# A change to a kernel

A Trainium2 kernel in raw Bass. Each change is traced through the code before it is run; then its result is given, and at the end why.

## The inputs

From the reference program:

~~~python
D_MODEL = 1024
BATCH = 1
SEQ = 256
DEPTH = 2
HEAD_DIM = 64
MEM_DIM = D_MODEL // 4
MEM_HEADS = MEM_DIM // HEAD_DIM
MEM_LEN = 256
FOX_DIM = D_MODEL - MEM_DIM
FOX_HEADS = FOX_DIM // HEAD_DIM
CONV_DIM = D_MODEL - MEM_DIM
CONV_WIDTH = 31
Q_BLOCK = 128
D_FF = ((8 * D_MODEL // 3 + 127) // 128) * 128
N_EXPERTS = 8
TOP_K = 2
EXPERT_FF = 7 * D_MODEL // 2
EXPERT_BLOCK = 128
N_FOX = (DEPTH + 1) // 2
N_CONV = DEPTH // 2
EPS = 1e-6
NEG_INF = -1e30
DEPTH_2 = 1
CHUNK = 64
N_DIFF_HEADS = 4
N_SB_HEADS = 8
DIFF_WIDTH = N_DIFF_HEADS * 2 * HEAD_DIM
SB_WIDTH = N_SB_HEADS * HEAD_DIM
MIX_WIDTH = DIFF_WIDTH + SB_WIDTH
IN_WIDTH = 3 * MIX_WIDTH
D_FF_2 = 4 * D_MODEL
ROPE_THETA = 10000.0
NORM_EPS = 1e-6
N_MOD = 6
_drawn_inputs = setup_inputs
def setup_inputs(seed=0):
    out = dict(first_inputs(seed))
    for name, value in second_inputs(seed + 1).items():
        if name != "x":
            out[name + "_2"] = value
    return out
def setup_inputs(seed=0):
    import zlib
    import numpy as np
    out = dict(_drawn_inputs(seed))
    spreads = {}
    factors = {'norm_mix': 3.631,
     'norm_mem': 8.0,
     'g_mq': 8.0,
     'g_mk': 8.0,
     'fox_g_q': 8.0,
     'fox_g_k': 7.895,
     'conv_b_in': 3.987,
     'conv_dw_b': 3.052,
     'conv_ln_g': 4.541,
     'conv_ln_b': 5.178,
     'ada_b_2': 3.416,
     'mix_norm_g_2': 8.0,
     'lambda_q1_2': 8.0,
     'lambda_k1_2': 8.0,
     'lambda_k2_2': 8.0,
     'diff_subln_g_2': 158.892,
     'ffn_norm_g_2': 18.603,
     'final_norm_g_2': 23.795}
    for name, (base, spread) in spreads.items():
        noise = np.random.default_rng([zlib.crc32(name.encode()), seed]).standard_normal(out[name].shape)
        drawn = base * np.exp(spread * noise) if base else spread * noise
        out[name] = __import__('jax').numpy.asarray(drawn.astype(out[name].dtype))
    for name, factor in factors.items():
        out[name] = (out[name] * factor).astype(out[name].dtype)
    return out
~~~

## The kernel

This version passes the check below. Parts that the changes do not touch are left out, as marked.

~~~python
from contextlib import ExitStack
import numpy as np
import concourse.bass as bass
from concourse import mybir
F32 = mybir.dt.float32
F32R = mybir.dt.float32r
I32 = mybir.dt.int32
U32 = mybir.dt.uint32
ALU = mybir.AluOpType
ACT = mybir.ActivationFunctionType
AX_X = mybir.AxisListType.X
P = 128
D = 1024
KT = D // P
T = 256
TT = T // P
HD = 64
FOX_HEADS = 12
MEM_HEADS = 4
FOX = FOX_HEADS * HD
# ... lines 21 to 40 left out
E = 8
# ... lines 42 to 44 left out
EXTRA = 3
MAXBLK = E + EXTRA
# ... lines 47 to 52 left out
RAW = 6
# ... lines 54 to 100 left out
V_CB, V_DWB, V_LNG, V_LNB = 48, 60, 66, 72
V_MIX2, V_FFN2, V_FIN2 = 78, 86, 94
V_SUB, V_FGQ, V_FGK, V_GMQ, V_GMK, V_LQ, V_LK = 102, 103, 104, 105, 107, 109, 110
# ... lines 104 to 112 left out
ADA_UNITS = 6 * D // T
def ffn_order(n, ins, out):
    order = []
# ... lines 116 to 120 left out
def with_modulation(order):
    out, n = [], 0
    for name in order:
        out.append(name)
        if name[0] == "d" and n < ADA_UNITS:
            per = 3 if int(name[1:]) % 3 == 0 else 2
            out += [f"ada{j}" for j in range(n, n + per)]
            n += per
    assert n == ADA_UNITS
# ... lines 130 to 136 stand in the diff
           + ffn_order(FF2_CH, ("a",), "b"))
UNITS = UNITS_A + UNITS_B
# ... lines 139 to 145 stand in the diff
MOE_UNITS = len(MOE_ORDER)
assert MOE_UNITS % RAW == 0 and MOE_UNITS % SPL == 0
MOE_USES = {6: ["T0", "T2", "T4", "T6", "G1"], 7: ["T1", "T3", "T5", "G0"]}
MOE_BANK = {use: (b, len(uses), j) for b, uses in MOE_USES.items() for j, use in enumerate(uses)}
class Sessions:
    def __init__(self):
        self.fills, self.drains, self.at = [0] * 8, [0] * 8, {}
    def add(self, name, bank, own_signal=False, own_drain=False):
        assert name not in self.at, name
        self.at[name] = (bank, self.fills[bank] + 1, self.drains[bank])
        if not own_drain:
            self.drains[bank] += 1
        if not own_signal:
            self.fills[bank] += 1
def build(nc, x_dram, mem_dram, c_dram, cst_dram, cols_dram, main_dram, moe_dram, out):
    ctx = ExitStack()
    with ctx:
# ... lines 163 to 165 left out
        def sem(name):
            if name not in sems:
                sems[name] = ctx.enter_context(nc.semaphore(name))
            return sems[name]
# ... lines 170 to 177 left out
        big = sb("big", [P, 8192])
# ... lines 179 to 181 left out
        att_p = sb("att_p", [P, 3, 512])
        att_pT = sb("att_pT", [P, 2, 512])
# ... lines 184 to 187 left out
        nmx = sb("nmx", [P, 3, TT])
        ssum = sb("ssum", [P, 3, TT])
        rsum = sb("rsum", [P, 3, TT])
        gq8 = sb("gq8", [P, 3])
# ... lines 192 to 216 left out
        def cc(at, n=P):
# ... lines 218 to 222 left out
        def view(at, a, b, base=None):
            return (big if base is None else base)[:, at:at + a * b].rearrange("p (a b) -> p a b", a=a)
        qT = view(0, 8, T)
        kz = view(2048, 16, T)
        vv = view(6144, TT, 1024)
        mem0 = view(0, KT, T)
        x_sq = big[:, 6144:8192]
# ... lines 230 to 232 left out
        glu_gate = att_pT[:, 0, :].rearrange("p (a b) -> p a b", a=2)
        mem1 = view(3328, KT, T)
        q1 = view(4864, 2, T)
        mkz1 = view(5376, MEM_HEADS, T)
        mv1 = view(6400, TT, MEM)
        c_row = big[:, 6400:6400 + D]
        diag = view(6912, DIAG_RING, P)
# ... lines 240 to 246 stand in the diff
        sq4 = big[:, 5888:7936]
        sel = view(5120, TT, CAP)
        scat = big[:, 5376:5376 + T]
        last_sel = view(5632, TT, CAP)
        last_sel_b = view(4096, TT, CAP)
        sb_l = view(2048, 4, 3 * P)
        normed = view(0, KT, T, sqz)
        q_odd = view(0, FOX // P, T, sqz)
# ... lines 255 to 257 left out
        sg = att_p
# ... lines 259 to 261 left out
        sub_r = att_pT
        att_flat = flat(att_p)
# ... lines 264 to 270 left out
        x_rows = nc.dram_tensor("x_rows", (MAXBLK + 1, P, D), F32).ap()
        y_rows = nc.dram_tensor("y_rows", (MAXBLK + 1, P, D), F32).ap()
        x_by_row = x_rows.rearrange("a p f -> (a p) f")
        y_by_row = y_rows.rearrange("a p f -> (a p) f")
        S = Sessions()
        def product(name, b):
            S.add(name, b, own_signal=True)
        S.add("nsum0", 6)
        product("mk0", 0)
        S.add("nsum1", 7)
        S.add("lam", 5)
        product("mv0", 1)
# ... lines 283 to 298 stand in the diff
            maps.extend(kinds)
            return range(first, len(maps))
        fox_maps = add_maps([
            dict(kind="fox" if h < FOX_HEADS else "mem", head=h,
                 q=(q_odd if h % 2 and h < FOX_HEADS else qT)[:, h // 2, :], k=kz[:, h, :],
                 v=[vv[:, t, HD * h:HD * h + HD] for t in range(TT)], row=HD * (h % 2), m=HD, to=h // 2)
            for h in range(FOX_HEADS + MEM_HEADS)])
        mem_maps = add_maps([
            dict(kind="mem", head=h, q=q1[:, h // 2, :], k=mkz1[:, h, :],
                 v=[mv1[:, t, HD * h:HD * h + HD] for t in range(TT)], row=HD * (h % 2), m=HD, to=CT + h // 2)
            for h in range(MEM_HEADS)])
        diff_maps = add_maps([
            dict(kind="diff", head=m, q=qT[:, m // 2, :], k=kz[:, m, :],
                 v=[vv[:, t, P * (m // 2):P * (m // 2) + P] for t in range(TT)], row=0, m=P, to=m // 2)
            for m in range(8)])
        T_LAG, PV_LAG = 3, 4
        MEM_STEPS = MEM_HEADS + PV_LAG
        FOX_SPLITS = {2: ("fv0",), 5: ("fv1",), 7: ("fv2",), 10: ("fo0",), 14: ("fo1",), 18: ("fo2",)}
        MEM_SPLITS = {4: "ci4", 5: "ci2", 6: "ci5"}
        DVE_MEM_SPLITS = {5: "ci4", 7: "ci2"}
        DIFF_SPLITS = {9: "sv0", 10: "sv1"}
        def add_attention(rng, turned=(2, 3), out=(4, 5)):
            n, a0 = len(rng), rng[0]
            for i in range(n + PV_LAG):
                if i < n:
                    S.add(f"sc{a0 + i}", (a0 + i) % 2)
                if 0 <= i - T_LAG < n:
                    S.add(f"pT{a0 + i - T_LAG}", turned[(a0 + i) % len(turned)])
                if 0 <= i - PV_LAG < n and (i - PV_LAG) % 2 == 0:
                    g = (a0 + i - PV_LAG) // 2
                    S.add(f"pv{g}", out[g % len(out)], own_signal=True)
        add_attention(fox_maps, (2,), (3,))
        for j in range(4):
            product(f"fo{j}", 4 + j)
        S.add("nsum2", 3)
        for c in range(FF0_CH):
            product(f"g{c}", 2 * c % 3)
            product(f"u{c}", (2 * c + 1) % 3)
        for j in range(4):
            product(f"down0_{j}", 4 + j)
        product("mk1", 1)
        S.add("nsum3", 4)
        product("mv1", 2)
# ... lines 342 to 400 left out
        def bank(name):
            return ps[:, S.at[name][0], :]
# ... lines 403 to 406 left out
        def wait_filled(eng, name):
            b, k, _ = S.at[name]
            eng.wait_ge(sem(f"filled{b}"), k)
# ... lines 410 to 414 left out
        def drained(name):
            return sem(f"drained{S.at[name][0]}")
# ... lines 417 to 425 left out
        SPLIT_STREAM = {name: s for s, name in enumerate(("mem0", "x", "ffn0", "mem1", "mix1", "mix2", "ffn2"))}
# ... lines 427 to 430 left out
        POOL_TILES = {"mem0": 0, "x": 5, "ffn0": 0, "mem1": KT, "mix1": 0, "mix2": 0, "ffn2": 0}
        def wait_lo(eng, name, k=None):
            before = list(POOL_TILES)[:SPLIT_STREAM[name]]
# ... lines 434 to 436 left out
            if mine < KT and (k is None or k >= mine):
                eng.wait_ge(sem("norm_lo_dve"), KT * len(before) - by_pool + (KT if k is None else k + 1) - mine)
        block = ctx.enter_context(nc.Block())
        @block.sync
        def _(sp):
            def load(n, nb=None):
                if n >= RAW:
                    before = UNITS[n - RAW]
                    if before not in POS:
                        sp.wait_ge(sem("ada_done"), int(before[3:]) + 1)
                    elif n >= U0 + RAW or n < U0:
                        sp.wait_ge(sem("lo_ready"), past_moe(POS[before] + 1, nb))
                    else:
                        sp.wait_ge(sem("lo_ready"), past_moe(POS0 + n - U0 - RAW + 1, nb))
                src = main_dram[n:n + 1, :, :].rearrange("a p f -> p (a f)")
                sp.dma_start(raw[:, n % RAW, :], src).then_inc(sem(f"ring_loaded{n % RAW}"), 16)
            def load_expert(j, e):
                s = (U0 + j) % RAW
                src = moe_dram[e, j:j + 1, :, :].rearrange("a b p f -> p (a b f)")
                sp.dma_start(raw[:, s, :], src).then_inc(sem(f"ring_loaded{s}"), 16)
            load(0)
            sp.dma_start(flat(mem0), mem_dram).then_inc(sem("ld_mem"), 16)
# ... lines 459 to 472 stand in the diff
                sp.wait_ge(sem("lo_ready"), POS0 + j - RAW + 1)
                load_expert(j, slice(0, 1))
                if j == 20:
                    sp.wait_ge(sem("x_scattered"), 16 * 2 * TT)
                    sp.dma_start(x_blk, x_rows[1:2, :, :].rearrange("a p f -> p (a f)")).then_inc(sem("x_loaded"), 16)
            sp.wait_ge(sem("moe_plan"), 2)
            nb = sp.value_load(nbt[0:1, 0:1], min_val=E, max_val=MAXBLK)
            last = sp.value_load(nbt[0:1, 1:2], min_val=E - 1, max_val=MAXBLK - 1)
            with sp.Fori(0, last) as i:
                e = sp.value_load(etab[0:1, bass.ds(i + 1, 1)], min_val=0, max_val=E - 1)
                for j in range(MOE_UNITS):
                    sp.wait_ge(sem("lo_ready"), i * MOE_UNITS + POS0 + MOE_UNITS + j - RAW + 1)
                    load_expert(j, bass.ds(e, 1))
                    if j == 12:
                        sp.wait_ge(sem("moe_y"), i * 2 + 3)
                        sp.dma_start(y_rows[bass.ds(i, 1), :, :].rearrange("a p f -> p (a f)"),
                                     y_tok).then_inc(sem("y_stored"), 16)
                    if j == 20:
                        b, per, use = MOE_BANK["G1"]
                        sp.wait_ge(sem(f"moe_filled{b}"), i * per + use + 1)
                        sp.dma_start(x_blk, x_rows[bass.ds(i + 2, 1), :, :].rearrange("a p f -> p (a f)")).then_inc(
# ... lines 494 to 496 left out
            for half in range(2):
                k = KT // 2 * half
                wait_raw(sp, "final", k + KT // 2 - 1)
                sp.dma_start(out[:, T * k:T * (k + KT // 2)],
                             sqz[:, T * k:T * (k + KT // 2)]).then_inc(sem("stored"), 16)
            sp.wait_ge(sem("stored"), 32)
        @block.gpsimd
        def _(pool):
            def zero_keys(keys, name):
                pool.memset(keys[:, :, :], 0.0).then_inc(sem(name), 1)
# ... lines 507 to 511 left out
            zero_keys(kz, "keys_zeroed")
            wait_lo(pool, "mem0")
            pool.wait_ge(sem("keys_zeroed"), 1)
            pool.memset(qT[HD:P, 0:FOX // P, :], 0.0).then_inc(sem("queries_zeroed"), 1)
            pool.wait_ge(sem("queries_zeroed"), 1)
            pool.memset(qT[HD:HD + 1, 0:FOX // P, :], 1.0).then_inc(sem("queries_one"), 1)
            pool.wait_ge(sem("queries_one"), 1)
            subtract_hi("x")
            wait_filled(pool, "foxf")
            wait_lo(pool, "x")
            pool.memset(q_odd[0:HD, :, :], 0.0).then_inc(sem("queries_zeroed"), 1)
            pool.wait_ge(sem("queries_zeroed"), 2)
            pool.memset(q_odd[0:1, :, :], 1.0).then_inc(sem("queries_one"), 1)
            pool.wait_ge(sem("queries_one"), 2)
            pool.wait_ge(sem("negc_ready"), 1)
            for odd in range(2):
                pool.dma_start(kz[HD * (1 - odd):HD * (1 - odd) + 1, odd:FOX_HEADS:2, :],
                               negc[odd:FOX_HEADS:2, :]).then_inc(sem("bias_rows"), 16)
            def normalise(rng):
                for a in rng:
                    w0, w1 = (P, 3 * P) if maps[a]["kind"] != "mem" else (T, 2 * T)
                    pool.wait_ge(sem("att_rsum"), a + 1)
                    pool.tensor_scalar(att_p[:, a % 3, 0:w0], att_p[:, a % 3, 0:w0], rsum[:, a % 3, 0:1], None,
                                       ALU.mult).then_inc(sem("att_probs"), 1)
                    pool.tensor_scalar(att_p[:, a % 3, w0:w1], att_p[:, a % 3, w0:w1], rsum[:, a % 3, 1:2], None,
                                       ALU.mult).then_inc(sem("att_probs"), 1)
            normalise(fox_maps)
            pool.wait_ge(sem("att_pv"), len(fox_maps))
            pool.dma_start(big[:, 3328:3328 + KT * T], mem_dram).then_inc(sem("ld_mem1"), 16)
            pool.dma_start(c_row, c_dram.broadcast_to([P, D])).then_inc(sem("ld_c"), 16)
            zero_keys(mkz1, "keys1_zeroed")
            pool.memset(upad_flat, 0.0).then_inc(sem("upad_zeroed"), 1)
# ... lines 544 to 558 left out
            pool.wait_ge(sem("rows_zeroed"), 32)
# ... lines 560 to 614 left out
        def _(act):
# ... lines 616 to 620 left out
            def split_hi(p, nb=None):
# ... lines 622 to 625 left out
                act.activation(wh[:, p % SPL, :], raw[:, n % RAW, :], ACT.Copy).then_inc(sem("hi_ready"), 1)
            def split_after(name, nb=None):
                p = POS[name] + SPL
                if p >= len(SPLIT):
                    return
                if nb is None and p >= POS0:
                    wait_loaded(act, U0 + p - POS0)
                    wait_done(act, name)
                    act.activation(wh[:, p % SPL, :], raw[:, (U0 + p - POS0) % RAW, :],
                                   ACT.Copy).then_inc(sem("hi_ready"), 1)
                else:
                    split_hi(p, nb)
            def square(src, dst, j):
                act.activation(dst[:, 512 * j:512 * j + 512], pair_of(src, j), ACT.Square).then_inc(sem("norm_sq"), 1)
            def norm_sd(k, scale):
                wait_filled(act, f"nsum{k}")
                act.activation(scale[:, :], bank(f"nsum{k}")[:, 0:T], ACT.Sqrt, scale=1.0 / D,
                               bias=eps).then_inc(drained(f"nsum{k}"), 1)
# ... lines 644 to 648 left out
            def norm_hi(name, src=normed):
                for k in range(KT):
                    wait_raw(act, name, k)
                    act.activation(xh[:, k, :], src[:, k, :], ACT.Copy).then_inc(sem("norm_hi"), 1)
            def norm_hi_shifted(name, at):
                for k in range(KT):
                    wait_raw(act, name, k)
                    act.activation(xh[:, k, :], normed[:, k, :], ACT.Identity,
                                   bias=mod[:, at + k:at + k + 1]).then_inc(sem("norm_hi"), 1)
            def qk_square(k, name):
                wait_done(act, name)
                if k >= 2:
                    wait_filled(act, f"qsum{k - 2}")
                act.activation(att_pT[:, k % 2, :], bank(name), ACT.Square).then_inc(sem("qk_sq"), 1)
            def qk_sd(k):
                wait_filled(act, f"qsum{k}")
                if k >= 2:
                    wait_drained(act, QK_UNITS[k - 2])
                act.activation(att_p[:, k % 2, :], bank(f"qsum{k}"), ACT.Sqrt, scale=1.0 / HD,
                               bias=eps).then_inc(drained(f"qsum{k}"), 1)
            def values_out(name, dst, nb=None):
                wait_done(act, name, nb)
                act.activation(dst, bank(name).rearrange("p (a b) -> p a b", a=TT), ACT.Copy).then_inc(drained(name), 1)
# ... lines 672 to 685 left out
            qk_square(0, "mk0")
            split_after("mk0")
            wait_done(act, "mv0")
            norm_hi("x")
            split_after("mv0")
            wait_filled(act, "nsum1")
            values_out("mv0", vv[:, :, FOX:D])
            qk_sd(0)
            wait_filled(act, "lam")
            act.activation(lam[:, 2:4], bank("lam")[:, 0:2], ACT.Exp).then_inc(drained("lam"), 1)
            act.wait_ge(sem("fox_negabs"), 1)
            link(act.activation(lsf[:, 1, :, :], lsf[:, 1, :, :], ACT.Exp))
# ... lines 698 to 737 stand in the diff
                        act.activation(xh[:, maps[2 * g]["to"], :], bank(f"pv{g}")[:, 0:T],
                                       ACT.Copy).then_inc(sem("mix_hi"), 1)
                    if meanwhile:
                        meanwhile(i)
            def beside_fox(i):
                if i == 3:
# ... lines 744 to 750 stand in the diff
                square(hT, sqz, j)
            norm_sd(2, rn)
            split_after("fo3")
            norm_hi("ffn0")
            act.wait_ge(sem("ld_c"), 16)
            act.activation(c_row, c_row, ACT.Silu).then_inc(sem("c_ready"), 1)
            def hidden_hi(c, name):
                wait_drained(act, name)
                act.activation(ah[:, c % 2, :], sg[:, c % 2, :], ACT.Copy).then_inc(sem("hid_hi"), 1)
# ... lines 760 to 786 left out
            for n, name in enumerate(CI_ORDER):
# ... lines 788 to 791 left out
                for t in range(2):
                    c = 2 * j + t
                    if j < 3:
                        ins = act.activation(abuf[:, c, :], bank(name)[:, T * t:T * t + T], ACT.Identity,
                                             bias=cols[:, V_CB + c:V_CB + c + 1])
                    else:
                        ins = act.activation(glu_gate[:, t, :], bank(name)[:, T * t:T * t + T], ACT.Sigmoid,
                                             bias=cols[:, V_CB + c:V_CB + c + 1])
# ... lines 800 to 813 left out
            def convolved(c):
                act.wait_ge(sem("tap_used"), taps_through(PE_CONV, c))
                act.activation(cacc[:, c, :], bank(f"conv{c}")[:, 0:T], ACT.Identity,
                               bias=cols[:, V_DWB + c:V_DWB + c + 1]).then_inc(drained(f"conv{c}"), 1)
            def meanwhile(i):
# ... lines 819 to 834 left out
            act.activation(rn[:, :], bank("lnvar")[:, 0:T], ACT.Sqrt, scale=1.0 / CONV,
                           bias=eps).then_inc(drained("lnvar"), 1)
            warm(ACT.Silu)
            def conv_hi(c):
                act.wait_ge(sem("conv_silu"), c + 1)
                act.activation(xh[:, c, :], cacc[:, c, :], ACT.Copy).then_inc(sem("conv_hi"), 1)
# ... lines 841 to 857 left out
            act.activation(logits, bank("router")[0:E, 0:T], ACT.Copy).then_inc(drained("router"), 1)
# ... lines 859 to 861 left out
            for j in range(4):
                wait_filled(act, f"ztok{j}")
                act.activation(z_tok[:, j // 2, 512 * (j % 2):512 * (j % 2) + 512], bank(f"ztok{j}"),
                               ACT.Copy, scale=rtok[:, j // 2:j // 2 + 1]).then_inc(drained(f"ztok{j}"), 1)
            act.wait_ge(sem("gate_diff"), 1)
            act.activation(pexp[:, 0:2], pexp[:, 0:2], ACT.Exp).then_inc(sem("gate_exp"), 1)
            for j in range(2):
                wait_filled(act, f"gather{j}")
                act.activation(four_of(xgh, j), bank(f"gather{j}"), ACT.Copy).then_inc(sem("gather_hi"), 1)
            act.wait_ge(sem("moe_plan"), 2)
            nb = act.value_load(nbt[0:1, 0:1], min_val=E, max_val=MAXBLK)
            with act.Fori(0, nb) as i:
                def split_next(j):
# ... lines 875 to 877 left out
                    act.activation(wh[:, p % SPL, :], raw[:, n % RAW, :], ACT.Copy).then_inc(sem("hi_ready"), 1)
                def turned_hi(c):
                    b, per, use = MOE_BANK[f"T{c}"]
                    act.wait_ge(sem(f"moe_filled{b}"), i * per + use + 1)
                    act.activation(ah[:, c % 2, :], ps[:, b, :], ACT.Copy).then_inc(sem("moe_hid_hi"), 1)
                for j, (kind, c, half) in enumerate(MOE_ORDER):
# ... lines 884 to 891 left out
                    if (kind, c) == ("d", MOE_CH - 2):
                        b, per, use = MOE_BANK[f"G{half}"]
                        act.wait_ge(sem(f"moe_filled{b}"), i * per + use + 1)
                        act.activation(four_of(xgh, half), ps[:, b, :], ACT.Copy).then_inc(sem("gather_hi"), 1)
                act.wait_ge(sem("y_stored"), i * 16 + 1)
                for g in range(2):
                    act.activation(y_tok[:, 512 * g:512 * g + 512], ps[:, 4 + g, :],
                                   ACT.Copy).then_inc(sem("moe_y"), 1)
# ... lines 900 to 905 left out
            for j, name in enumerate(ROPED):
# ... lines 907 to 909 left out
                act.activation(att_pT[:, j % 2, :], bank(name), ACT.Copy).then_inc(drained(name), 1)
# ... lines 911 to 914 left out
            for j in range(2):
                wait_done(act, f"sq{j}", nb)
                act.activation(pair_of(qT, 2 + j), bank(f"sq{j}"), ACT.Copy, scale=SCALE).then_inc(drained(f"sq{j}"), 1)
                split_after(f"sq{j}", nb)
            act.wait_ge(sem("keys_zeroed"), 2)
            for j in range(2):
# ... lines 921 to 923 left out
                act.activation(kz[HD:P, 9 + 4 * j:12 + 4 * j:2, :], src[HD:P, :, :],
                               ACT.Copy).then_inc(drained(f"sk{j}"), 1)
# ... lines 926 to 931 left out
            def sb_hi(g):
                act.wait_ge(sem("sb_pv"), 2 * (g + 1))
                act.activation(xh[:, 4 + g, :], bank(f"sbo{g}")[:, 0:T], ACT.Copy).then_inc(sem("sb_hi"), 1)
            act.wait_ge(sem("att_pv"), len(maps))
            for j in range(2):
                for g in range(2):
                    wait_drained(act, f"pv{diff_maps[0] // 2 + 2 * j + g}")
                act.activation(att_pT[:, j, :], pair_of(qT, j), ACT.Square).then_inc(sem("sub_sq"), 1)
            for g in range(SB_PAIRS + 1):
                for i in pair(g):
                    act.wait_ge(sem("sb_abs"), i + 1)
                    act.activation(sb_l[:, i % 4, :], sb_l[:, i % 4, :], ACT.Exp).then_inc(sem("sb_exp_abs"), 1)
                for i in pair(g):
                    act.wait_ge(sem("sb_exp_abs"), i + 1)
                    act.activation(sb_l[:, i % 4, :], sb_l[:, i % 4, :], ACT.Ln, bias=1.0).then_inc(sem("sb_log1p"), 1)
                if g == 0:
                    for j in range(2):
                        wait_filled(act, f"sub{j}")
                        act.activation(sub_r[:, j, :], bank(f"sub{j}"), ACT.Sqrt, scale=1.0 / P,
                                       bias=eps).then_inc(drained(f"sub{j}"), 1)
                for i in pair(g - 1):
# ... lines 953 to 955 left out
                    act.activation(sb_a[:, i % 2, :], sb_b[:, i % 4, :], ACT.Exp).then_inc(sem("sb_exp"), 1)
                if g >= 1:
                    act.wait_ge(sem("sub_out"), g)
                    act.activation(xh[:, g - 1, :], qT[:, g - 1, :], ACT.Copy).then_inc(sem("sub_hi"), 1)
# ... lines 960 to 982 left out
        def _(pe):
# ... lines 984 to 1006 left out
            def head_sum(k):
                pe.wait_ge(sem("qk_sq"), k + 1)
                claim(pe, f"qsum{k}")
                mm(bank(f"qsum{k}"), headones, att_pT[:, k % 2, :], start=True, stop=True).then_inc(filled(f"qsum{k}"), 1)
            def by_channels(name, nb=None, ready=None):
                h, l = weights(name, KT, nb)
                claim(pe, name)
                steps = [(t, k) for k in range(KT) for t in range(2)] if ready else [(t, k) for t in range(2) for k in range(KT)]
                for t, k in steps:
                    if ready and t == 0:
                        ready(k)
                    c = slice(P * t, P * t + P)
                    ins = exact(bank(name)[:, T * t:T * t + T], (h[:, k, c], l[:, k, c]), (xh[:, k, :], xl[:, k, :]),
                                k == 0 and (t == 0 or not ready), k == KT - 1, skip_group_check=bool(ready))
                ins.then_inc(sem("unit_done"), 1)
            def arriving(stream):
                return lambda k: wait_lo(pe, stream, k)
            def by_tokens(name, nb=None):
                h, l = weights(name, KT, nb)
                claim(pe, name)
                for t in range(TT):
                    for k in range(KT):
                        c = slice(P * t, P * t + P)
                        ins = exact(bank(name)[:, T * t:T * t + T], (xh[:, k, c], xl[:, k, c]), (h[:, k, :], l[:, k, :]),
                                    k == 0, k == KT - 1)
                ins.then_inc(sem("unit_done"), 1)
# ... lines 1033 to 1040 left out
            def down(name, acc, c, last, count, nb=None):
# ... lines 1042 to 1047 left out
                for o in range(KT):
                    for k in range(2):
                        n = slice(P * o, P * o + P)
# ... lines 1051 to 1055 left out
            by_channels("mk0", ready=arriving("mem0"))
            norm_sum(1, x_sq)
            pe.wait_ge(sem("lam_prod"), 2)
            claim(pe, "lam")
            mm(bank("lam")[:, 0:2], ones, lam[:, 0:2], start=True, stop=True).then_inc(filled("lam"), 1)
            by_tokens("mv0")
            head_sum(0)
# ... lines 1063 to 1071 stand in the diff
                    claim(pe, "cum")
                    lf = lsf[:, 0, :, :]
                    cum = bank("cum")
                    mm(cum[0:FOX_HEADS, 0:P], lf[:, 0, :], tri, start=True, stop=True)
                    mm(cum[0:FOX_HEADS, P:T], lf[:, 0, :], ones, start=True, stop=False)
                    mm(cum[0:FOX_HEADS, P:T], lf[:, 1, :], tri, start=False, stop=True)
                    mm(cum[:, T:T + FOX_HEADS], tri, lf[:, 0, :], start=True, stop=True)
# ... lines 1079 to 1087 stand in the diff
                    wait_drained(pe, "mq0")
                elif h < FOX_HEADS and h % 4 == 0:
                    wait_drained(pe, f"fq{h // 4}")
                    wait_drained(pe, f"fk{h // 4}")
            def values_ready(h):
                if h == FOX_HEADS:
                    wait_drained(pe, "mv0")
                elif h < FOX_HEADS and h % 4 == 0:
                    wait_drained(pe, f"fv{h // 4}")
                if h == 0:
                    wait_drained(pe, "fk1")
            def attention(rng, turned=None, ready=None, values=None, meanwhile=None):
                n, a0 = len(rng), rng[0]
                for i in range(n + PV_LAG):
                    if i < n:
                        a = a0 + i
                        m, s = maps[a], bank(f"sc{a}")
                        full = m["kind"] == "mem"
                        if ready:
                            ready(i)
                        claim(pe, f"sc{a}")
                        for t, (at, nk) in enumerate(((0, T), (T, T)) if full else ((0, P), (P, T))):
                            ins = mm(s[:, at:at + nk], m["q"][:, P * t:P * t + P], m["k"][:, 0:nk],
                                     start=True, stop=True)
                        ins.then_inc(filled(f"sc{a}"), 1)
                    if 0 <= i - T_LAG < n:
                        a = a0 + i - T_LAG
                        pe.wait_ge(sem("att_probs"), 2 * (a + 1))
                        order = (0, 2, 1, 3) if maps[a]["kind"] == "mem" else (0, 1, 2)
                        turn(f"pT{a}", [(P * c, att_p[:, a % 3, P * o:P * o + P]) for c, o in enumerate(order)])
                    if turned:
                        turned(i)
                    if 0 <= i - PV_LAG < n:
                        a = a0 + i - PV_LAG
                        m, g = maps[a], a // 2
                        if values:
                            values(i - PV_LAG)
                        if a % 2 == 0:
                            claim(pe, f"pv{g}")
                        o = bank(f"pv{g}")[m["row"]:m["row"] + m["m"], :]
                        wait_drained(pe, f"pT{a}")
                        pT = att_pT[:, a % 2, :]
                        second = m["kind"] == "diff" and a % 2 == 1
                        last = m["kind"] != "diff" or a % 2 == 1
                        mm(o[:, 0:T], m["v"][0], pT[:, 0:T], start=not second, stop=False, skip_group_check=True)
                        if m["kind"] == "mem":
                            ins = mm(o[:, 0:T], m["v"][1], pT[:, T:2 * T], start=False, stop=last,
                                     skip_group_check=True)
                        else:
                            ins = mm(o[:, P:T], m["v"][1], pT[:, T:T + P], start=False, stop=last,
                                     skip_group_check=True)
                        ins.then_inc(sem("att_pv"), 1)
                    if meanwhile:
                        meanwhile(i)
# ... lines 1142 to 1166 left out
            def beside_fox(i):
# ... lines 1168 to 1172 left out
            pe.wait_ge(sem("bias_rows"), 32)
# ... lines 1174 to 1420 left out
            for j in range(2):
                pe.wait_ge(sem("sub_sq"), j + 1)
                claim(pe, f"sub{j}")
                mm(bank(f"sub{j}"), ones, att_pT[:, j, :], start=True, stop=True).then_inc(filled(f"sub{j}"), 1)
# ... lines 1425 to 1458 left out
        def _(dve):
# ... lines 1460 to 1467 left out
            def col(at):
                return cols[:, at:at + 1]
# ... lines 1470 to 1475 left out
            def split_after(name, nb=None):
                p = POS[name] + SPL
                if p >= len(SPLIT):
                    return
                if nb is None and p >= POS0:
                    dve.wait_ge(sem("hi_ready"), p + 1)
                    rest(wl[:, p % SPL, :], raw[:, (U0 + p - POS0) % RAW, :],
                         wh[:, p % SPL, :]).then_inc(sem("lo_ready"), 1)
                else:
                    split_lo(p, nb)
# ... lines 1486 to 1516 left out
            def qk_scale(name, outs):
                k = QK_UNITS.index(name)
                r = att_p[:, k % 2, :]
                wait_drained(dve, f"qsum{k}")
                link(V.reciprocal(r, r))
                heads = bank(name).rearrange("p (a b) -> p a b", a=2)
                r2 = r.rearrange("p (a b) -> p a b", a=2)
                for dst, lo, hi, gain in outs:
                    ins = stt(dst, heads[lo:hi, :, :], gain[lo:hi, :], r2[lo:hi, :, :], ALU.mult, ALU.mult)
                ins.then_inc(drained(name), 1)
            def keys(name, keys_, at, gain):
                qk_scale(name, [(keys_[0:HD, at:at + 4:2, :], 0, HD, gain),
                                (keys_[HD:P, at + 1:at + 4:2, :], HD, P, gain)])
# ... lines 1530 to 1536 left out
            V.tensor_tensor(lam[:, 1:2], lam[:, 4:5], headones[:, HD:HD + 1], ALU.mult).then_inc(sem("lam_prod"), 1)
# ... lines 1538 to 1543 left out
            split_after("mk0")
            norm_lo("x")
            split_after("mv0")
            dve.wait_ge(sem("keys_zeroed"), 1)
            keys("mk0", kz, FOX_HEADS, col(V_GMK))
            wait_filled(dve, "foxf")
            V.tensor_tensor(lsf[:, 0, :, :], bank("foxf")[:, 0:2 * FOX_HEADS].rearrange("p (a b) -> p a b", a=2),
                            cols[:, V_BF:V_BF + FOX_HEADS].unsqueeze(1).broadcast_to([P, TT, FOX_HEADS]),
                            ALU.add).then_inc(drained("foxf"), 1)
            wait_drained(dve, "foxf")
            stt(lsf[:, 1, :, :], lsf[:, 0, :, :], -1.0, lsf[:, 0, :, :], ALU.mult,
                ALU.min).then_inc(sem("fox_negabs"), 1)
            dve.wait_ge(sem("fox_log1p"), 1)
# ... lines 1557 to 1564 stand in the diff
                    wait_filled(dve, "cum")
# ... lines 1566 to 1577 stand in the diff
                    if i < n:
                        a = a0 + i
                        m, s, p = maps[a], bank(f"sc{a}"), att_p[:, a % 3, :]
                        wait_filled(dve, f"sc{a}")
                        if a >= 3:
                            wait_filled(dve, f"pT{a - 3}")
                        if m["kind"] == "fox":
# ... lines 1585 to 1590 left out
                            w0, w1 = P, 3 * P
                        elif m["kind"] == "diff":
# ... lines 1593 to 1596 left out
                            w0, w1 = P, 3 * P
                        else:
                            V.tensor_copy(p, s).then_inc(drained(f"sc{a}"), 1)
                            w0, w1 = T, 2 * T
                        wait_drained(dve, f"sc{a}")
                        for t, (lo, hi) in enumerate(((0, w0), (w0, w1))):
                            V.tensor_reduce(nmx[:, a % 3, t:t + 1], p[:, lo:hi], AX_X, ALU.max,
                                            negate=True).then_inc(sem("att_max"), 1)
                    if 0 <= i - 1 < n:
                        a = a0 + i - 1
                        dve.wait_ge(sem("att_exp"), 2 * (a + 1))
# ... lines 1608 to 1612 left out
                    if 0 <= i - out_lag < n and (i - out_lag) % 2 == 1:
                        g = (a0 + i - out_lag) // 2
                        o, to = bank(f"pv{g}")[:, 0:T], maps[2 * g]["to"]
                        if maps[a0]["kind"] == "diff":
                            dve.wait_ge(sem("att_pv"), 2 * (g + 1))
                            V.tensor_copy(qT[:, to, :], o).then_inc(drained(f"pv{g}"), 1)
# ... lines 1619 to 1671 left out
            V.tensor_tensor(router_w, router_w, gains(V_FFN + 8).unsqueeze(2).broadcast_to([P, KT, E]),
# ... lines 1673 to 1675 left out
            V.tensor_scalar(lt8[:, :, E:E + 1], ei.unsqueeze(2), -1.0, float(E - 1), ALU.mult, ALU.add)
            wait_drained(dve, "lam")
            link(V.tensor_tensor(lam[:, 5:6], lam[:, 3:4], lam[:, 2:3], ALU.subtract))
            link(V.tensor_scalar(lam[:, 6:7], lam[:, 5:6], LAMBDA_INIT, None, ALU.subtract))
            link(V.tensor_scalar(lam[:, 7:8], col(V_SUB), 1.0 - LAMBDA_INIT, None, ALU.mult))
            split_after("mk1")
            split_after("mv1")
            dve.wait_ge(sem("keys1_zeroed"), 1)
# ... lines 1684 to 1690 stand in the diff
                    w = col(V_TAP + CT * tap + c)
                    u = upad[:, c, tap:tap + T]
                    if tap == 0:
                        ins = V.tensor_scalar(cacc[:, c, :], u, w, col(V_DWB + c), ALU.mult, ALU.add)
                    else:
                        if c == 3 and tap == SHARED:
# ... lines 1697 to 1707 left out
            qk_scale("mq1", [(q1[:, :, :], 0, P, gq8[:, 2:3])])
# ... lines 1709 to 1717 left out
            def meanwhile(i):
# ... lines 1719 to 1774 left out
            two = lambda r: plan_f[:, r, :].rearrange("p (a b) -> p a b", a=TT)
# ... lines 1776 to 1861 left out
            dve.wait_ge(sem("keys_zeroed"), 2)
            def rope(j):
# ... lines 1864 to 1873 left out
                if j < 2:
                    V.tensor_tensor(qT[:, 2 * j:2 * j + 2, :], t1, t2, ALU.add).then_inc(sem("rope_done"), 1)
# ... lines 1876 to 1887 left out
            wait_filled(dve, f"pT{len(maps) - 1}")
# ... lines 1889 to 1895 left out
            def sub_rest(q):
                dve.wait_ge(sem("sub_hi"), q + 1)
                rest(xl[:, q, :], qT[:, q, :], xh[:, q, :]).then_inc(sem("sub_lo"), 1)
# ... lines 1899 to 1903 left out
            for g in range(SB_PAIRS):
# ... lines 1905 to 1918 left out
                stt(qT[:, g, :], qT[:, g, :], lam[:, 7:8], r, ALU.mult, ALU.mult).then_inc(sem("sub_out"), 1)
# ... lines 1920 to 1974 left out
        per = len(units) // len(prefixes)
# ... lines 1976 to 1999 left out
    for j, (kind, c, half) in enumerate(MOE_ORDER):
# ... lines 2001 to 2013 left out
    for at, name in ((V_MIX, "norm_mix"), (V_MEM, "norm_mem"), (V_FFN, "norm_ffn"), (V_CB, "conv_b_in"),
                     (V_DWB, "conv_dw_b"), (V_LNG, "conv_ln_g"), (V_LNB, "conv_ln_b"), (V_MIX2, "mix_norm_g_2"),
                     (V_FFN2, "ffn_norm_g_2"), (V_FIN2, "final_norm_g_2"), (V_SUB, "diff_subln_g_2"),
                     (V_ADA, "ada_b_2"), (V_TAP, "conv_dw")):
        put(at, A[name])
    for at, name in ((V_FGQ, "fox_g_q"), (V_FGK, "fox_g_k"), (V_GMQ, "g_mq"), (V_GMK, "g_mk")):
# ... lines 2020 to 2039 left out
        drams.append(nc.dram_tensor(name, a.shape, F32, kind="ExternalInput").ap())
# ... lines 2041 to 2045 left out
~~~

## The check

Each version is built for the chip and then run in the instruction-level simulator with its race detector on. The run must end, and the outputs must be finite and agree with the reference within bounds. A version can fail by a data race, a semaphore race, a deadlock, NaN or inf, wrong values, a read of memory that it has not written, or a refusal by the build. The simulator fills memory that was never written with NaN and refuses most reads of bytes that still belong to an earlier tile.

## Change 1, to the kernel above

~~~diff
--- before.py
+++ after.py
@@ -130,7 +130,8 @@
     return out
 FF0_ORDER = with_modulation(ffn_order(FF0_CH, ("g", "u"), "d"))
 CI_ORDER = ["ci0", "ci3", "ci1", "ci4", "ci2", "ci5"]
-UNITS_A = (["mk0", "mv0", "mq0"] + [f"{w}{j}" for w in ("fq", "fk", "fv") for j in range(3)]
+PROJ = ["fq0", "fk0", "fv0", "fq1", "fk1", "fq2", "fk2", "fv1"]
+UNITS_A = (["mk0", "mv0", "mq0"] + PROJ + ["fv2"]
            + [f"fo{j}" for j in range(4)] + FF0_ORDER + ["mk1", "mv1", "mq1"] + CI_ORDER
            + [f"co{j}" for j in range(4)])
 UNITS_B = ([f"{w}{j}" for w in ("dq", "dk", "dv", "sq", "sk", "sv") for j in range(2)] + [f"wo{j}" for j in range(4)]
@@ -139,7 +140,7 @@
 NUMBER = {name: n for n, name in enumerate(UNITS)}
 SPLIT = [name for name in UNITS if not name.startswith("ada")]
 POS = {name: p for p, name in enumerate(SPLIT)}
-QK_UNITS = ["mk0", "mq0", "fq0", "fq1", "fq2", "fk0", "fk1", "fk2", "mk1", "mq1"]
+QK_UNITS = ["mk0", "mq0", "fq0", "fk0", "fq1", "fk1", "fq2", "fk2", "mk1", "mq1"]
 U0 = len(UNITS_A)
 POS0 = len([name for name in UNITS_A if name in POS])
 MOE_ORDER = [(name[0], int(name[1:]), half) for name in ffn_order(MOE_CH, ("g", "u"), "d") for half in range(2)]
@@ -240,7 +241,6 @@
         z_tok = view(0, TT, D)
         y_tok = big[:, 2048:3072]
         x_blk = big[:, 3072:4096]
-        zeros = big[:, 0:D]
         upad_flat = big[:, 0:CT * (PAD + T)]
         y_got = [view(0, TT, D), view(5888, TT, D)]
         y_kept = y_got[0]
@@ -283,16 +283,15 @@
         S.add("qsum0", 4)
         S.add("foxf", 2)
         product("mq0", 3)
-        product("fq0", 7)
-        S.add("qsum1", 5)
-        S.add("cum", 6)
-        for j, b in zip(range(1, 6), (0, 1, 2, 3, 6)):
-            product(f"{'fq' if j < 3 else 'fk'}{j % 3}", b)
-            S.add(f"qsum{1 + j}", 4 + (1 + j) % 2)
-        product("fv0", 7)
-        S.add("qsum7", 5)
-        product("fv1", 4)
-        product("fv2", 7)
+        for n, (name, b) in enumerate(zip(PROJ, (7, 0, 1, 2, 3, 6, 7, 1))):
+            product(name, b)
+            asked = (["mq0"] + PROJ)[n]
+            if asked in QK_UNITS:
+                k = QK_UNITS.index(asked)
+                S.add(f"qsum{k}", 4 + k % 2)
+            if n == 0:
+                S.add("cum", 6)
+        product("fv2", 4)
         maps = []
         def add_maps(kinds):
             first = len(maps)
@@ -459,14 +458,17 @@
             sp.dma_start(cst[:, 0:C_ROT], cst_dram[:, 0:C_ROT]).then_inc(sem("ld_cst"), 16)
             sp.dma_start(cols[:, :], cols_dram).then_inc(sem("ld_cols"), 16)
             sp.dma_start(flat(hT), x_dram).then_inc(sem("ld_x"), 16)
+            def zero_rows():
+                sp.wait_ge(sem("keys_zeroed"), 1)
+                zeros = kz[:, 0:4, :].rearrange("p a b -> p (a b)").unsqueeze(1)
+                sp.dma_start(x_rows.rearrange("a p f -> p a f"),
+                             zeros.broadcast_to([P, MAXBLK + 1, D])).then_inc(sem("rows_zeroed"), 16)
+                sp.dma_start(y_rows[E - 1:MAXBLK + 1, :, :].rearrange("a p f -> p a f"),
+                             zeros.broadcast_to([P, MAXBLK + 2 - E, D])).then_inc(sem("rows_zeroed"), 16)
             for n in range(1, U0):
+                if n == NUMBER["fk1"]:
+                    zero_rows()
                 load(n)
-                if n == NUMBER["u2"]:
-                    sp.wait_ge(sem("upad_zeroed"), 1)
-                    sp.dma_start(x_rows.rearrange("a p f -> p a f"),
-                                 zeros.unsqueeze(1).broadcast_to([P, MAXBLK + 1, D])).then_inc(sem("rows_zeroed"), 16)
-                    sp.dma_start(y_rows[E - 1:MAXBLK + 1, :, :].rearrange("a p f -> p a f"),
-                                 zeros.unsqueeze(1).broadcast_to([P, MAXBLK + 2 - E, D])).then_inc(sem("rows_zeroed"), 16)
                 if n == 2:
                     sp.dma_start(cst[:, C_ROT:C_END], cst_dram[:, C_ROT:C_END]).then_inc(sem("ld_cst_rest"), 16)
             for j in range(MOE_UNITS):
@@ -698,40 +700,46 @@
             act.activation(lsf[:, 1, :, :], lsf[:, 1, :, :], ACT.Ln, bias=1.0).then_inc(sem("fox_log1p"), 1)
             qk_square(1, "mq0")
             split_after("mq0")
-            for j in range(6):
-                name = UNITS_A[3 + j]
-                qk_square(2 + j, name)
-                split_after(name)
-                qk_sd(1 + j)
+            for j, name in enumerate(PROJ):
+                asked = (["mq0"] + PROJ)[j]
+                if name in QK_UNITS:
+                    qk_square(QK_UNITS.index(name), name)
+                else:
+                    values_out(name, vv[:, :, T * int(name[2]):T * int(name[2]) + T])
+                if name != "fv1":
+                    split_after(name)
+                if asked in QK_UNITS:
+                    qk_sd(QK_UNITS.index(asked))
                 if j == 0:
                     wait_filled(act, "cum")
                     act.activation(negc[0:FOX_HEADS, :], bank("cum")[0:FOX_HEADS, 0:T], ACT.Copy,
                                    scale=-1.0).then_inc(sem("negc_ready"), 1)
-            values_out("fv0", vv[:, :, 0:T])
-            qk_sd(7)
-            values_out("fv1", vv[:, :, T:2 * T])
             warm(ACT.Exp)
-            def attention(rng, meanwhile=None, before=None, out_lag=PV_LAG + 1):
+            def attention(rng, meanwhile=None, before=None, out_lag=PV_LAG + 1, turned_first=False):
                 n, a0 = len(rng), rng[0]
+                def exponentials(a):
+                    w0, w1 = (P, 3 * P) if maps[a]["kind"] != "mem" else (T, 2 * T)
+                    act.wait_ge(sem("att_max"), 2 * (a + 1))
+                    for t, (lo, hi) in enumerate(((0, w0), (w0, w1))):
+                        act.activation(att_p[:, a % 3, lo:hi], att_p[:, a % 3, lo:hi], ACT.Exp,
+                                       bias=nmx[:, a % 3, t:t + 1],
+                                       accum_out=ssum[:, a % 3, t:t + 1]).then_inc(sem("att_exp"), 1)
+                def turned_out(a):
+                    w = 3 * P if maps[a]["kind"] != "mem" else 4 * P
+                    wait_filled(act, f"pT{a}")
+                    if a >= 2:
+                        act.wait_ge(sem("att_pv"), a - 1)
+                    act.activation(att_pT[:, a % 2, 0:w], bank(f"pT{a}")[:, 0:w],
+                                   ACT.Copy).then_inc(drained(f"pT{a}"), 1)
                 for i in range(n + PV_LAG + 1):
                     if before:
                         before(i)
-                    if i < n:
-                        a = a0 + i
-                        w0, w1 = (P, 3 * P) if maps[a]["kind"] != "mem" else (T, 2 * T)
-                        act.wait_ge(sem("att_max"), 2 * (a + 1))
-                        for t, (lo, hi) in enumerate(((0, w0), (w0, w1))):
-                            act.activation(att_p[:, a % 3, lo:hi], att_p[:, a % 3, lo:hi], ACT.Exp,
-                                           bias=nmx[:, a % 3, t:t + 1],
-                                           accum_out=ssum[:, a % 3, t:t + 1]).then_inc(sem("att_exp"), 1)
+                    if i < n and not turned_first:
+                        exponentials(a0 + i)
                     if 0 <= i - T_LAG < n:
-                        a = a0 + i - T_LAG
-                        w = 3 * P if maps[a]["kind"] != "mem" else 4 * P
-                        wait_filled(act, f"pT{a}")
-                        if a >= 2:
-                            act.wait_ge(sem("att_pv"), a - 1)
-                        act.activation(att_pT[:, a % 2, 0:w], bank(f"pT{a}")[:, 0:w],
-                                       ACT.Copy).then_inc(drained(f"pT{a}"), 1)
+                        turned_out(a0 + i - T_LAG)
+                    if i < n and turned_first:
+                        exponentials(a0 + i)
                     if 0 <= i - out_lag < n and (i - out_lag) % 2 == 1 and maps[a0]["kind"] != "diff":
                         g = (a0 + i - out_lag) // 2
                         act.wait_ge(sem("att_pv"), 2 * (g + 1))
@@ -744,7 +752,7 @@
                     values_out("fv2", vv[:, :, 2 * T:3 * T])
                 for name in FOX_SPLITS.get(i, ()):
                     split_after(name)
-            attention(fox_maps, beside_fox, out_lag=PV_LAG)
+            attention(fox_maps, beside_fox, out_lag=PV_LAG, turned_first=True)
             warm(ACT.Sqrt)
             for j in range(4):
                 wait_drained(act, f"fo{j}")
@@ -1063,9 +1071,14 @@
             pe.wait_ge(sem("ld_cols"), 16)
             narrow("foxf", cols[:, V_WF:V_RT].rearrange("p (k n) -> p k n", k=KT), FOX_HEADS, "x")
             by_channels("mq0", ready=arriving("x"))
-            for j in range(6):
-                by_channels(UNITS_A[3 + j])
-                head_sum(1 + j)
+            for j, name in enumerate(PROJ):
+                if name in QK_UNITS:
+                    by_channels(name)
+                else:
+                    by_tokens(name)
+                asked = (["mq0"] + PROJ)[j]
+                if asked in QK_UNITS:
+                    head_sum(QK_UNITS.index(asked))
                 if j == 0:
                     pe.wait_ge(sem("ld_cst_rest"), 16)
                     pe.wait_ge(sem("fox_logf"), 1)
@@ -1079,9 +1092,6 @@
                     mm(cum[:, T + FOX_HEADS:T + 2 * FOX_HEADS], ones, lf[:, 0, :], start=True, stop=False)
                     mm(cum[:, T + FOX_HEADS:T + 2 * FOX_HEADS], tri, lf[:, 1, :], start=False,
                        stop=True).then_inc(filled("cum"), 1)
-            by_tokens("fv0")
-            head_sum(7)
-            by_tokens("fv1")
             def fox_ready(h):
                 if h == FOX_HEADS:
                     wait_drained(pe, "mk0")
@@ -1557,8 +1567,11 @@
             stt(lsf[:, 0, :, :], lsf[:, 0, :, :], 0.0, lsf[:, 1, :, :], ALU.min,
                 ALU.subtract).then_inc(sem("fox_logf"), 1)
             split_after("mq0")
-            for j in range(6):
-                split_after(UNITS_A[3 + j])
+            for j, name in enumerate(PROJ):
+                if name != "fv1":
+                    split_after(name)
+                asked = (["mq0"] + PROJ)[j]
+                at = asked[2]
                 if j == 0:
                     qk_scale("mq0", [(qT[:, 6:8, :], 0, P, gq8[:, 1:2])])
                     wait_lo(dve, "x")
@@ -1566,12 +1579,13 @@
                     dve.wait_ge(sem("negc_ready"), 1)
                     V.tensor_copy(flat(ctok), bank("cum")[:, T:T + 2 * FOX_HEADS]).then_inc(drained("cum"), 1)
                     wait_drained(dve, "cum")
-                elif j < 4:
-                    qk_scale(f"fq{j - 1}", [(qT[0:HD, 2 * j - 2:2 * j, :], 0, HD, gq8[:, 0:1]),
-                                            (q_odd[HD:P, 2 * j - 2:2 * j, :], HD, P, gq8[:, 0:1])])
-                else:
-                    keys(f"fk{j - 4}", kz, 4 * (j - 4), col(V_FGK))
-            keys("fk2", kz, 8, col(V_FGK))
+                elif asked[:2] == "fq":
+                    two = slice(2 * int(at), 2 * int(at) + 2)
+                    qk_scale(asked, [(qT[0:HD, two, :], 0, HD, gq8[:, 0:1]), (q_odd[HD:P, two, :], HD, P, gq8[:, 0:1])])
+                elif asked[:2] == "fk":
+                    if asked == "fk0":
+                        dve.wait_ge(sem("rows_zeroed"), 32)
+                    keys(asked, kz, 4 * int(at), col(V_FGK))
             def attention(rng, meanwhile=None, out_lag=PV_LAG + 1):
                 n, a0 = len(rng), rng[0]
                 for i in range(n + PV_LAG + 1):
@@ -1684,7 +1698,6 @@
             keys("mk1", mkz1, 0, col(V_GMK + 1))
             split_after("mq1")
             dve.wait_ge(sem("upad_zeroed"), 1)
-            dve.wait_ge(sem("rows_zeroed"), 32)
             def convolve(first, last):
                 for n in range(first, last):
                     c, tap = DVE_CONV[n]
~~~

### Trace

1. Diff in order, alterations only.
 - `PROJ`, `UNITS_A`: projection order becomes fq0 fk0 fv0 fq1 fk1 fq2 fk2 fv1, then fv2.
 - `QK_UNITS`: query and key units interleaved to match.
 - `zeros = big[:, 0:D]` removed.
 - Sessions: banks 7,0,1,2,3,6,7,1 for PROJ, qsums on 4 and 5, cum on 6, fv2 on 4.
 - SP: the zeroing of `x_rows` and `y_rows` moves from u2 to fk1, with kz heads 0 to 3 as source and a wait on `keys_zeroed`.
 - ACT: the loop runs over PROJ, and `turned_first` swaps two parts of `attention`.
 - PE: the loop runs over PROJ.
 - DVE: the loop runs over PROJ, `rows_zeroed` is awaited before fk0's keys, and the later `rows_zeroed` wait before `convolve` goes.

2. Positions: mk0 0, mv0 1, mq0 2, fq0 3, fk0 4, fv0 5, fq1 6, fk1 7, fq2 8, fk2 9, fv1 10, fv2 11, fo0 12. The old list also had twelve names before fo0, so later numbers stay put.

3. Do PE's claims follow the order of the sessions? PE runs fq0, qsum1, cum; fk0, qsum2; fv0, qsum3; fq1; fk1, qsum4; fq2, qsum5; fk2, qsum6; fv1, qsum7. `S.add` gives the same sequence: `asked` is mq0, fq0, fk0, fv0 (none), fq1, fk1, fq2, fk2. Bank 6 takes cum and then fq2; bank 7 takes fq0 and then fk2; bank 1 takes fv0 and then fv1. Each bank's order agrees with the claims.

4. Does the square, sum and scale chain turn on itself? At j=1 ACT does `qk_square(3)`, which waits for qsum1; PE made that after fq0. Then `qk_sd(2)` waits for qsum2, made by PE after fk0, and for mk0 drained. At j=3 fq1 is square 4 and waits for qsum2, already filled; no sd follows. At j=7 ACT drains fv1, then `qk_sd(7)` waits for qsum7 and for QK_UNITS[5] = fk1, scaled by DVE at j=5. No cycle shows here.

5. `turned_first`: at i=3 ACT waits for pT0 before the exponentials of map 3. pT0 needs `att_probs` of map 0, hence exponentials 0, done at i=0. DVE's scores of map 3 overwrite `att_p[:, 0]` only after `wait_filled(dve, f"pT{a - 3}")`, and that fill needs nothing from map 3. The swap closes.

6. The zero source. SP waits `keys_zeroed` 1 and starts two DMAs reading `kz[:, 0:4, :]`: all 128 partitions, 4·256 = 1024 columns, a legal broadcast view. They write 12 blocks of `x_rows` and 5 of `y_rows`, 512 KiB each, about 8.5 MiB in all. At the roughly 358 GB/s HBM limit that the Trainium skill's DMA page gives, that is above 20 µs, so these reads of kz last long. Completion is `rows_zeroed` 32.

7. Who writes kz heads 0 to 3 meanwhile? DVE's `keys("mk0", kz, FOX_HEADS, ...)` writes heads 12 to 15: disjoint. `keys("fk0", kz, 0, ...)` writes heads 0 to 3, behind `dve.wait_ge(sem("rows_zeroed"), 32)`; closed. fk1 and fk2 write heads 4 to 11.

8. Pool also writes kz: `pool.dma_start(kz[HD * (1 - odd):HD * (1 - odd) + 1, odd:FOX_HEADS:2, :], negc[...])`. With odd=0 this is partition 64, heads 0, 2, 4, ...; with odd=1 it is partition 0, heads 1, 3, 5, .... Heads 0, 2 and 1, 3 lie inside the zero source. Which wait orders this after the zeroing DMAs?
 Pool's waits before it are: `keys_zeroed`, norm_lo of mem0 and x, norm_hi of x, `queries_zeroed`, `queries_one`, foxf filled, `negc_ready` 1. Its `rows_zeroed` 32 wait comes further down, after `normalise(fox_maps)`.

9. Could `negc_ready` imply the zeroing is complete? ACT raises it in trip j=0 after cum is filled. cum needs `fox_logf` and PE's fq0 work; none of those waits for `rows_zeroed`. DVE's wait on `rows_zeroed` is in trip j=2, after `dve.wait_ge(sem("negc_ready"), 1)` of j=0. So `negc_ready` stands before anything that has seen `rows_zeroed`.
 In the other direction, SP's `zero_rows()` has no wait on `bias_rows`; it goes out after load(6), which waits only for the first lo split. The two DMAs are unordered. The Trainium skill's DMA page gives the completion semaphore as the ordering a kernel author has, and these two DMAs are on different queues, SP's and Pool's. One writes kz[64, 0, :] while the other may read it: a data race. If the write lands first, `-cumulative` values reach the zero rows too.

10. Splits. Loop trips on ACT and DVE call `split_after` for every name but fv1, so also for fv0, producing p = 5+SPL. `FOX_SPLITS = {2: ("fv0",), 5: ("fv1",), 7: ("fv2",), ...}` is not in the diff, and ACT's `beside_fox` still runs `for name in FOX_SPLITS.get(i, ()): split_after(name)`. Is fv0 split twice? Before, the loop stopped at the fk units, so i=2 was its only split. Now i=2 repeats it on ACT, after fk2's split has already made p = 9+SPL.

11. What the repeat does: it writes `wh[:, 5 % SPL, :]` again from the raw slot of unit 5+SPL and adds one to `hi_ready`. SP's `load(11+SPL)` refills that raw slot once lo_ready reaches 6+SPL, long reached. ACT's printed splits have gone only to 9+SPL, so nothing printed shows ACT seeing that load complete. SPL and the body of `split_hi` are left out, but the surplus increment is certain: later `hi_ready` waits of p+1 in DVE pass one split early. That is a second disorder, again a race with wrong weights behind it. Surplus increments loosen waits, so this fault does not itself cause a hang.

12. Remaining places. The removed DVE wait on `rows_zeroed` before `convolve` protected `upad_flat`, which shared `big[:, 0:D]` with the old zero source; kz is now the source and fk0 waits, so its removal is sound. Both increments of `rows_zeroed` are awaited at the full 32, so no partial count is used. fv2 on bank 4 comes after qsum6, and fo0 follows on the same bank.

13. Weighing. Two faults stand. The earlier is the bias-row DMA writing kz heads 0 to 3, unordered with the zeroing DMAs' reads of them; both are live during the projections, and no printed line joins them. The later is fv0 split twice, at fox step 2. Both are of the same kind, unordered accesses, which the race detector should meet before any comparison of values. The forecast is a data race.

Verdict before the run: it fails with a data race (chance of passing: 3 in 100).

### Result

The version failed with a data race.

~~~text
RaceCondition: Single-core race (core 0)
WRITE(big) without proper synchronization with prior op READ(big) that updates rows_zeroed to 16, but this WRITE only waited on rows_zeroed >= 0. Both are SDMA packets (numbered per (queue, engine) ring, over the whole run, in the order their producers registered them): prior is packets on HWDGE queue of SP (qSPDynamicHW) engines 0,1,2,3,4,5,6,7,8,9,10,11,12,13,14,15 (#12 on engine 0); current is packets on SWDGE queue 0 (qPoolDynamic) engines 0,1,2,3,4,5,6,7,8,9,10,11,12,13,14,15 (#0 on engine 0): different DMA queues, and nothing but a waited semaphore orders packets across queues. Remedy: w [cut]
Prior Instruction I-66 :  SP DMACopy wait:S[keys_zeroed]>=1 out=[dt.float32@x_rows_set:[[1024, 128], [131072, 12], [1, 1024]]] in=[dt.float32@big_set+2048:[[8192, 128], [0, 12], [1, 1024]]] queue=qSPDynamicHW mode=Copy oob_is_err=True cce_op=AluOpType.bypass single_packet=False ant_dge_precooked=True  update:S[rows_zeroed]+=16
Current Instruction I-939 :  PL DMACopy wait:S[negc_ready]>=1 out=[dt.float32@big_set+526336:[[8192, 1], [512, 6], [1, 256]]] in=[dt.float32@plan_f_set:[[512, 6], [1, 1], [1, 256]]] queue=qPoolDynamic mode=Copy oob_is_err=True cce_op=AluOpType.bypass single_packet=False ant_dge_precooked=False  update:S[bias_rows]+=16
~~~

## Trying a fix

Steps 8 and 9 found it. I-66 is SP's first zeroing DMA, reading `kz[:, 0:4, :]` at big+2048 and raising `rows_zeroed` to 16; I-939 is Pool's `odd=0` bias DMA. Pool must wait for the full 32, before either bias DMA. Step 10's repeated fv0 split is mended in `FOX_SPLITS`.

~~~diff
--- before.py
+++ after.py
@@ -313,5 +313,5 @@
         T_LAG, PV_LAG = 3, 4
         MEM_STEPS = MEM_HEADS + PV_LAG
-        FOX_SPLITS = {2: ("fv0",), 5: ("fv1",), 7: ("fv2",), 10: ("fo0",), 14: ("fo1",), 18: ("fo2",)}
+        FOX_SPLITS = {5: ("fv1",), 7: ("fv2",), 10: ("fo0",), 14: ("fo1",), 18: ("fo2",)}
         MEM_SPLITS = {4: "ci4", 5: "ci2", 6: "ci5"}
         DVE_MEM_SPLITS = {5: "ci4", 7: "ci2"}
@@ -527,4 +527,5 @@
             pool.wait_ge(sem("queries_one"), 2)
             pool.wait_ge(sem("negc_ready"), 1)
+            pool.wait_ge(sem("rows_zeroed"), 32)
             for odd in range(2):
                 pool.dma_start(kz[HD * (1 - odd):HD * (1 - odd) + 1, odd:FOX_HEADS:2, :],
~~~

The full count of 32 proves that both zeroing DMAs have read kz before a bias row is written. SP's zeroing needs only `keys_zeroed` and early splits, so the new wait closes no cycle. Without the fv0 entry each unit is split once, in order: fk2 in the loop, then fv1 at step 5. The left-out DVE side likely reads `FOX_SPLITS` too; if it does not, a second split fault stays. Chance of passing: 82 in 100.

The patched version passed the check.

The run confirms that the patched version passes the check; it was not run on a chip. The wait for 32 cures the race. It also holds back the bias rows of heads 4 to 11, which the zeroing never reads, so that overlap is given up. The wait was not run without the `FOX_SPLITS` edit, so that the repeated split would have failed is not proven. The forecast guessed at left-out lines for the DVE side.

## Why change 1 failed

The deciding rule is the one on the Trainium skill's DMA page, which the message repeats: across queues, only a waited completion semaphore orders one DMA after another. Before the change the zeroing read `big[:, 0:D]`, not kz, and started after Pool's `upad` memset, which stands behind the wait for all the fox maps' `att_pv`. A chip has the same unordered accesses, and rows 0 and 64 of the zeroed blocks could receive bias values. What that does to the output was not run.

The trace in hindsight. The forecast was right, and steps 8 and 9 decided it. Step 5 has a false clause: "that fill needs nothing from map 3". On PE in trip 3 the `sc3` matmuls are issued before `pT0`, so the fill follows map 3's scores; no cycle follows, since those scores need only `sc1` drained on their bank. Steps 10 and 11 found a second fault, `fv0` in `FOX_SPLITS` while the loop already splits it. The run stopped before it, so its effect is not known from a run; the patched version has the entry removed. Step 11 rested on SPL and on the left-out lines of `split_hi`; it calls that whole body left out, but its last line, the activation that raises `hi_ready`, is printed.

To carry over. When a DMA's source moves to another buffer, list every later writer of the bytes it reads, DMAs on other queues included, and check that each is ordered after those reads, for instance by its own wait for the reader's full completion count or through an engine that has waited for it. When units move into a loop, check every table that still names them.
